# A change to a kernel

A Trainium2 kernel in raw Bass. Each change is traced through the code before it is run; then its result is given, and at the end why.

## The inputs

From the reference program:

~~~python
D_MODEL = 1024
BATCH = 1
SEQ = 1024
DEPTH = 1
GRID_W = 64
CTX_LEN = 256
D_MIX = D_MODEL
D_MLSTM = D_MIX // 2
D_CONV = D_MIX - D_MLSTM
M_HEADS = 4
V_DIM = D_MLSTM // M_HEADS
QK_DIM = V_DIM // 2
D_QK = M_HEADS * QK_DIM
N_GATES = 4 * M_HEADS
CHUNK = 128
CONV_WIDTH = 31
N_EXPERTS = 64
TOP_K = 8
D_EXPERT = D_MODEL // 4
D_SHARED = D_EXPERT
ROUTE_SCALE = 2.5
EXPERT_BLOCK = 128
EPS = 1e-6
IN_SPLITS = (D_QK, 2 * D_QK, 2 * D_QK + D_MLSTM, 2 * D_QK + 2 * D_MLSTM,
             2 * D_QK + 2 * D_MLSTM + N_GATES, 2 * D_QK + 2 * D_MLSTM + N_GATES + D_CONV)
D_IN = 2 * D_QK + 2 * D_MLSTM + N_GATES + 2 * D_CONV
CHUNK_2 = 64
LEFT_CHUNKS = 8
BAND = LEFT_CHUNKS + 1
ATTN_HEADS = 8
HEAD_DIM = 64
D_ATTN = ATTN_HEADS * HEAD_DIM
MAX_REL = 256
REL_FUTURE = CHUNK_2 - 1
N_REL = REL_FUTURE + MAX_REL + 1
D_SSM = D_MODEL // 2
SSM_GROUP = 16
SSM_GROUPS = D_SSM // SSM_GROUP
SSM_STATE = 64
STEP_MIN = 0.001
STEP_MAX = 0.1
N_BRANCH = 2
N_GROUPS = 4
TOP_K_2 = 2
def setup_inputs(seed=0):
    out = dict(first_inputs(seed))
    for name, value in second_inputs(seed + 1).items():
        if name != "x":
            out[name + "_2"] = value
    return out
def setup_inputs(seed=0):
    import zlib
    import numpy as np
    out = dict(_drawn_inputs(seed))
    spreads = {}
    factors = {'conv_ln_b': 2.819,
     'mix_norm_gain_2': 3.657,
     'b_gate_2': 8.0,
     'q_gain_2': 8.0,
     'k_gain_2': 5.985,
     'rel_bias_2': 5.44,
     'ssm_lambda_re_2': 64.0,
     'ssm_log_step_2': 18.887,
     'ssm_b_re_2': 31.728,
     'ssm_b_im_2': 24.624,
     'ssm_c_re_2': 28.848,
     'ssm_c_im_2': 24.952,
     'b_glu_2': 23.275,
     'group_bias_2': 46.705,
     'expert_bias_2': 33.413,
     'ssm_lambda_im_2': 6.289,
     'ffn_norm_gain_2': 4.721}
    for name, (base, spread) in spreads.items():
        noise = np.random.default_rng([zlib.crc32(name.encode()), seed]).standard_normal(out[name].shape)
        drawn = base * np.exp(spread * noise) if base else spread * noise
        out[name] = jnp.asarray(drawn.astype(out[name].dtype))
    for name, factor in factors.items():
        out[name] = (out[name] * factor).astype(out[name].dtype)
    return out
~~~

## The kernel

This version passes the check below. Parts that the changes do not touch are left out, as marked.

~~~python
import math
from contextlib import ExitStack
import concourse.bass as bass
from concourse import mybir
F32 = mybir.dt.float32
F32R = mybir.dt.float32r
I32 = mybir.dt.int32
ACT = mybir.ActivationFunctionType
ALU = mybir.AluOpType
AX_X = mybir.AxisListType.X
P = 128
D = 1024
KD = D // P
T = 1024
NT = T // P
CTX = 256
NC = CTX // P
# ... lines 18 to 22 left out
N_GT = 4 * H1
# ... lines 24 to 28 left out
GRID = 64
# ... lines 30 to 37 left out
        self.sem, self.n = nc.alloc_semaphore(name), 0
# ... lines 39 to 51 left out
    sb = lambda name, shape, dt=F32: nc.alloc_sbuf_tensor(name, shape, dt)
    s.psum = nc.alloc_psum_tensor("psum", [P, 8 * 512], F32)
    s.bank = [s.psum[:, i * 512:(i + 1) * 512] for i in range(8)]
# ... lines 55 to 70 left out
    s.hT = sb("hT", [P, KD, T])
# ... lines 72 to 80 left out
def sem(s, name):
    s.sems.append(s.nc.alloc_semaphore(name))
    return s.sems[-1]
# ... lines 84 to 87 left out
def here(s):
# ... lines 89 to 91 left out
class FirstNorm:
# ... lines 93 to 95 left out
        sb = lambda n: s.mixer.enter_context(s.nc.sbuf_tensor(n, [P, self.ALL], F32))
# ... lines 97 to 100 left out
        self.turned, self.moved_a, self.moved_v = (sem(s, f"norm_{x}") for x in ("turned", "moved_a", "moved_v"))
# ... lines 102 to 121 left out
    def inverse(self, dve, part):
        c, half = self.s.dve_c, self.part(part).stop // 2
# ... lines 124 to 136 left out
        act.activation(self.tile(i), self.tile(i), ACT.Copy, scale=self.rs[:, i:i + 1]).then_inc(self.scaled_a, 1)
# ... lines 138 to 142 left out
        to = s.hcT[:, k, :] if g == 0 else s.hT[:, k, (g - 1) * n:g * n]
# ... lines 144 to 300 left out
class LaterSections:
# ... lines 302 to 330 left out
    def multiply(self, act, q):
        s = self.s
        kh = q % 2
        act.wait_ge(self.ada_in[q % 2], 16 * (q // 2 + 1))
        for k in range(self.KH):
            n = self.KH * q + k
            if n >= 2:
                act.wait_ge(self.added, n - 1)
            act.activation(self.products[:, n % 2, :], self.slots[q % 2][:, k, :], ACT.Copy,
                           scale=s.cond[:, kh * self.KH + k, 0:1]).then_inc(self.product_ready, 1)
        act.wait_ge(self.product_ready, self.KH * (q + 1))
        act.sem_inc(self.ada_used, 1)
    def add(self, pool, q):
        j, kh = divmod(q, 2)
        to = self.part[:, j % 2, :]
        if kh == 0 and j >= 2:
            pool.wait_ge(self.tile_done, self.at[j - 2] + 1)
        for k in range(self.KH):
            n = self.KH * q + k
            pool.wait_ge(self.product_ready, n + 1)
            if kh == 0 and k == 0:
                pool.tensor_copy(to, self.products[:, n % 2, :]).then_inc(self.added, 1)
            else:
                pool.wait_ge(self.added, n)
                pool.tensor_tensor(to, to, self.products[:, n % 2, :], ALU.add).then_inc(self.added, 1)
    def tensor(self, pe, j, bank):
        s = self.s
        pe.wait_ge(self.added, 2 * self.KH * (j + 1))
        if (2 + j // 2) % 3 == 2:
            return pe.matmul(bank[:, :], s.ones[:, :], self.part[:, j % 2, :], start=True, stop=True)
        for m in range(4):
            last = pe.matmul(bank[:, m:m + 1], self.part[:, j % 2, m * P:(m + 1) * P], s.ones[:, 0:1], start=True, stop=True)
        return last
    def finish(self, dve, j, bank):
        s, c = self.s, self.s.dve_c
        section, half = 2 + j // 2, j % 2
# ... lines 367 to 392 left out
def stage_project(s):
# ... lines 394 to 396 left out
    place = []
# ... lines 398 to 400 left out
        place.append(count[kind in by_act])
    first = {kind: min(i for i, p in enumerate(plan) if p[0] == kind) for kind in ("qk", "v", "kt", "gt", "o", "ga", "gb")}
    last_of = {kind: max(i for i, p in enumerate(plan) if p[0] == kind) for kind in ("qk", "v", "kt", "gt", "o", "ga", "gb")}
    gated = [i for i, entry in enumerate(plan) if entry[0] == "ga"]
    with nc.sbuf_tensor("b_gt", [P, 2, N_GT], F32) as b_gt:
# ... lines 406 to 408 left out
        tile_done, moved_v, moved_a = sem(s, "proj_tile_done"), sem(s, "proj_moved_v"), sem(s, "proj_moved_a")
# ... lines 410 to 413 left out
        with nc.Block() as block, nc.sbuf_tensor("w_gt", [P, KD, N_GT], F32) as w_gt, \
                nc.sbuf_tensor("ada_part", [P, 2, 512], F32) as part, \
# ... lines 416 to 471 left out
            def _(dve):
# ... lines 473 to 489 left out
                for i, (kind, a, n) in enumerate(plan):
# ... lines 491 to 504 left out
                    if kind == "qk":
                        width = CTX if n == 2 else 512
                        bias = s.vec[:, VEC["b_qk"] + a:VEC["b_qk"] + a + 1]
                        moved = dve.tensor_scalar(s.qkT[:, a, n * 512:n * 512 + width], bank[:, 0:width], bias,
                                                  DK ** -0.5 if a >= 2 else 1.0, ALU.add, ALU.mult)
                    elif kind == "v":
                        moved = dve.tensor_tensor(s.v_aug[:, a, :, 0:DV], bank[:, :].rearrange("p (h v) -> p h v", h=H1),
                                                  b_v.rearrange("p (h v) -> p h v", h=H1), ALU.add)
                    elif kind == "gt":
                        moved = dve.tensor_tensor(s.gates[:, a, :], bank[:, 0:N_GT], b_gt[:, 0, :], ALU.add)
                    elif kind == "o":
# ... lines 516 to 519 left out
                        moved = dve.sem_inc(moved_v, 1)
                        dve.sem_inc(o_added, 1)
                        continue
                    else:
# ... lines 524 to 529 left out
                        moved = dve.scalar_tensor_tensor(to, bank[:, :].rearrange("p (r w) -> p r w", w=GRID), bias,
# ... lines 531 to 591 left out
        for to, g0 in ((V["LI"], 0), (V["FG"], H1)):
# ... lines 593 to 615 left out
    def tensor(self, pe, step, bank):
        s, flat, ET = self.s, self.flat, self.ET
        if step == 0:
            pe.wait_ge(self.lf_ready, 1)
            for i, w in enumerate((s.tri_le, s.tri_ge, s.ones)):
                last = pe.matmul(bank[:, i * P:i * P + NCOL], w[:, :], flat(self.V["FG"]), start=True, stop=True)
        elif step == 1:
            pe.wait_ge(self.e_ready, 1)
            last = pe.transpose(bank[0:NCOL, 0:P], flat(s.E), s.ident[:, :])
        elif step == 2:
            pe.wait_ge(self.scans_ready, 2)
            for d in range(2):
                last = pe.transpose(bank[:, d * P:d * P + NCOL], ET[:, 1 + d, :], s.ident[0:NCOL, 0:NCOL])
        else:
            pe.wait_ge(self.mt_ready, 1)
            last = pe.transpose(bank[0:NCOL, 0:P], flat(self.V["tmp"]), s.ident[:, :])
        return last
# ... lines 633 to 669 left out
    def load(self, sp, slot, c0, name, to=0, n=512):
# ... lines 671 to 686 left out
    sb = lambda name, shape: s.mixer.enter_context(nc.sbuf_tensor(name, shape, F32))
# ... lines 688 to 700 left out
def stage_mlstm(s):
# ... lines 702 to 716 left out
    with ExitStack() as stack:
        sb = lambda n, shape: stack.enter_context(nc.sbuf_tensor(n, shape, F32))
# ... lines 719 to 724 left out
        R = lambda ap: ap.bitcast(F32R)
# ... lines 726 to 734 left out
        with nc.Block() as block:
# ... lines 736 to 861 left out
            def _(dve):
# ... lines 863 to 898 left out
                for p, (j, d, k) in enumerate(pairs):
# ... lines 900 to 904 left out
                    if v >= 0:
# ... lines 906 to 914 left out
                        first = j < (bwd_tile(t) if not d else t + NC)
# ... lines 916 to 943 left out
def stage_mix(s):
    nc = s.nc
    N, NU = 512, NT // 2
    h_inv, h_root, h_ready, turned, moved_v, moved_a = (sem(s, f"x_{x}") for x in ("h_inv", "h_root", "h_ready", "turned", "moved_v", "moved_a"))
    half = lambda u, k: s.bank[4 + 2 * (u % 2) + k // 2][:, (k % 2) * 2 * P:(k % 2 + 1) * 2 * P]
    to_hT = lambda u, k: s.hT[:, k, u * 2 * P:(u + 1) * 2 * P]
    gain = lambda k: s.vec[:, VEC["norm_g"] + k:VEC["norm_g"] + k + 1]
    with nc.Block() as block:
# ... lines 952 to 983 left out
        def _(act):
            act.wait_ge(h_inv, 1)
            act.activation(s.hs[:, :], s.hs[:, :], ACT.Sqrt).then_inc(h_root, 1)
            for u in range(NU):
# ... lines 988 to 993 left out
                for k in range(2, H1):
                    act.activation(to_hT(u, k), half(u, k), ACT.Copy, scale=gain(k)).then_inc(moved_a, 1)
class OutNorm:
# ... lines 997 to 1002 left out
        sb = lambda n, shape, dt=F32: stack.enter_context(nc.sbuf_tensor(f"{name}_{n}", shape, dt))
# ... lines 1004 to 1020 left out
        self.done, self.moved, self.y_summed, self.y_inverted, self.y_rooted, self.y_scaled = (
            new(x) for x in ("done", "moved", "y_summed", "y_inverted", "y_rooted", "y_scaled"))
# ... lines 1023 to 1027 left out
        self.stored = [new(f"stored{i}") for i in range(self.SLOTS)]
# ... lines 1029 to 1034 left out
    R = staticmethod(lambda ap: ap.bitcast(F32R))
    split = staticmethod(lambda x: x.rearrange("p (q k) -> p k q", k=KD))
    whole = staticmethod(lambda x: x.rearrange("p (k q) -> p k q", k=KD))
    def wait_x(self, eng, t):
        if self.post is None:
            eng.wait_ge(self.moved, 2 * (t + 1))
# ... lines 1041 to 1045 left out
    def sync(self, sp):
# ... lines 1047 to 1067 left out
        for i in range(self.SLOTS):
            sp.wait_ge(self.stored[i], 16 * len(range(i, NT, self.SLOTS)))
    def store(self, sp, t):
        self.wait_normed(sp, t)
        sp.dma_start(self.rows_to[t * P:(t + 1) * P, :], self.y[:, t % self.SLOTS, :]).then_inc(self.stored[t % self.SLOTS], 16)
    def products(self, pe, i, ks):
        R = self.R
        t, n = divmod(i, 2)
        to = self.s.bank[i % 4]
# ... lines 1077 to 1100 left out
    def tensor(self, pe):
        s = self.s
        for r, column in enumerate(self.columns):
            for k in range(KD):
                last = pe.matmul(s.bank[4 + 2 * r + k // 4][:, (k % 4) * P:(k % 4 + 1) * P], column(k).to_broadcast([P, P]), s.ident[:, :],
                                 start=True, stop=True)
            last.then_inc(self.spread, 1)
        for k in range(0, KD, 2):
            pe.wait_ge(self.w_ready, k // 2 + 1)
            for q in range(2):
                pe.wait_ge(self.src_ready[q], k // 2 + 1)
            for i in range(4):
                last = self.products(pe, i, (k, k + 1))
                if k == KD - 2:
                    last.then_inc(self.done, 1)
        for t in range(2, NT + 1):
            if t < NT:
                for i in (2 * t, 2 * t + 1):
                    pe.wait_ge(self.moved, i - 3)
                    self.products(pe, i, range(KD)).then_inc(self.done, 1)
            if t >= self.LAG + 1:
                self.route(pe, t - self.LAG - 1)
            self.turn(pe, t - self.LAG)
        self.router.tensor_between(pe)
        self.turn(pe, NT - 1)
        self.route(pe, NT - 2)
        self.route(pe, NT - 1)
        self.router.tensor_behind(pe)
    def scalar(self, act):
        s, R = self.s, self.R
        act.wait_ge(self.spread, len(self.columns))
        if self.shift:
            act.activation(self.whole(self.shift_row[:, :]), self.split(s.psum[:, 3072:4096]), ACT.Copy).then_inc(self.shift_set, 1)
        for k in range(KD):
            act.activation(R(self.src_high[:, k, :]), self.src_T[:, k, :], ACT.Copy).then_inc(self.src_cut, 1)
            if k % 2 == 1:
                act.wait_ge(self.w_in[k // 2], 16)
                act.activation(R(self.w_high[:, k - 1:k + 1, :]), self.w[:, k - 1:k + 1, :], ACT.Copy).then_inc(self.w_cut, 1)
        def sum_y(t):
            act.wait_ge(self.moved, 2 * (t + 1))
# ... lines 1141 to 1153 left out
        def move(t):
            for h in range(2):
                act.wait_ge(self.turned, 2 * t + h + 1)
                act.activation(s.hT[:, 4 * h:4 * h + 4, t * P:(t + 1) * P], s.bank[4 + h].rearrange("p (k q) -> p k q", k=4), ACT.Copy).then_inc(self.turned_moved, 1)
# ... lines 1158 to 1180 left out
    def add(self, eng, t):
        if t < 2:
            eng.wait_ge(self.x_in, 16 * NT)
        eng.wait_ge(self.y_scaled, t + 1)
        x = self.s.x[:, t, :]
        eng.tensor_tensor(x, x, self.y[:, t % self.SLOTS, :], ALU.add).then_inc(self.added[t % 2], 1)
# ... lines 1187 to 1192 left out
    def take(self, dve, t):
        s = self.s
        for i in (2 * t, 2 * t + 1):
            dve.wait_ge(self.done, i + 1)
            if i % 2 == 0 and t >= self.SLOTS and self.post is not None:
                dve.wait_ge(self.turned, 2 * (t - self.SLOTS + 1))
                dve.wait_ge(self.stored[t % self.SLOTS], 16 * (t // self.SLOTS))
# ... lines 1200 to 1202 left out
            dve.tensor_tensor(to, s.bank[i % 4], other, ALU.add).then_inc(self.moved, 1)
# ... lines 1204 to 1208 left out
    def norm(self, dve, t):
        s = self.s
        dve.wait_ge(self.x_rooted, t + 1)
        if self.post is None and t >= self.SLOTS:
            dve.wait_ge(self.turned, 2 * (t - self.SLOTS + 1))
            dve.wait_ge(self.stored[t % self.SLOTS], 16 * (t // self.SLOTS))
# ... lines 1215 to 1274 left out
class Moe:
    def __init__(self, s, name, E, K, F, direct, acc=None, second=None):
        self.name, self.E, self.K, self.F = name, E, K, F
        self.NB = T * K // P + E
# ... lines 1279 to 1290 left out
    def hold_weights(self, s, buffers, w_gate, w_up, w_down):
# ... lines 1292 to 1294 left out
        self.gu_in = [sem(s, f"{self.name}_gu_in{r}") for r in range(self.RAW)]
# ... lines 1296 to 1315 left out
    def cut_high(self, act, e, r, ep):
        act.wait_ge(self.gu_in[r], 32 * (ep + 1))
        for part in (self.GATE, self.UP):
            at = (r % 2) * 4096 + part.start
            act.activation(self.high[:, at:at + 2048].bitcast(F32R), self.raw[r][:, part], ACT.Copy).then_inc(self.w_high, 1)
        act.wait_ge(self.dn_in[r], 16 * (ep + 1))
        act.activation(self.high_down[:, r * 2048:(r + 1) * 2048].bitcast(F32R), self.raw[r][:, self.DOWN], ACT.Copy).then_inc(self.w_high, 1)
    def cut_low(self, dve, e, r, i):
        part = (self.GATE, self.UP, self.DOWN)[i]
        at = r * 6144 + part.start
        hi = self.high_down[:, r * 2048:(r + 1) * 2048] if i == 2 else self.high[:, (r % 2) * 4096 + part.start:(r % 2) * 4096 + part.stop]
        dve.wait_ge(self.w_high, 3 * e + i + 1)
        dve.tensor_tensor(self.low[:, at:at + 2048].bitcast(F32R), self.raw[r][:, part], hi, ALU.subtract).then_inc(self.w_low, 1)
    def add_slot(self, s, r):
        self.raw.append(self.buffers.enter_context(s.nc.sbuf_tensor(f"{self.name}_raw{r}", [P, 6144], F32)))
    def load_gate_up(self, sp, e, r):
        for part, src in zip((self.GATE, self.UP), self.sources):
            sp.dma_start(self.raw[r][:, part], src[bass.ds(e, 1), :, :].rearrange("o (p k) f -> p (o k f)", p=P)).then_inc(self.gu_in[r], 16)
# ... lines 1334 to 1351 left out
class Router1:
    HALF = NT // 2
    def __init__(self, s, mo):
        self.s, self.mo, E = s, mo, mo.E
# ... lines 1356 to 1358 left out
        self.shared = Shared(s, mo)
    def hold(self, stack):
        E = self.mo.E
        sb = lambda n, shape: stack.enter_context(self.s.nc.sbuf_tensor(n, shape, F32))
# ... lines 1363 to 1370 left out
    def load_middle(self, sp, out):
        out.wait_kept(sp, 1)
        sp.wait_ge(out.scaled, 5)
        self.shared.load_gate_up(sp)
    def load_later(self, sp, out):
        out.wait_kept(sp, 2)
        sp.wait_ge(out.scaled, NT)
        self.shared.load_down(sp)
# ... lines 1379 to 1387 stand in the diff
            pe.wait_ge(self.w_in, 32)
        q = t % self.HALF
        for k in range(KD):
            last = pe.matmul(s.bank[6 + t // self.HALF][:, q * E:(q + 1) * E], s.hT[:, k, t * P:(t + 1) * P], self.w[:, k, :],
                             start=(k == 0), stop=(k == KD - 1))
        last.then_inc(self.logits_done, 1)
    def score_half(self, act, h):
        s, E, H = self.s, self.mo.E, self.HALF
        act.wait_ge(self.logits_done, H * (h + 1))
        act.activation(self.score[:, h * H:(h + 1) * H, :], s.bank[6 + h][:, 0:H * E].rearrange("p (t e) -> p t e", e=E), ACT.Sigmoid).then_inc(self.scored, 1)
    def scalar(self, act, t):
        if t == self.HALF:
# ... lines 1400 to 1407 left out
    def vector(self, dve, t):
        if t == self.HALF:
# ... lines 1410 to 1412 left out
            for i in range(self.HALF):
                self.choose(dve, i)
    def finish(self, dve):
        c = self.s.dve_c
        dve.wait_ge(self.scored, 2)
        for t in range(self.HALF, NT):
# ... lines 1419 to 1427 left out
def stage_dispatch(s, mo, gate, mask, start, idx, row_w, side=None):
    nc = s.nc
    E, K, NB, name = mo.E, mo.K, mo.NB, mo.name
# ... lines 1431 to 1433 left out
    R, CHUNKS = TC * K, ND // TC
    F = lambda ap: ap.bitcast(F32R)
    with ExitStack() as stack:
        sb = lambda n, shape, dt=F32: stack.enter_context(nc.sbuf_tensor(f"{name}_{n}", shape, dt))
        key, blocks, before = sb("key", [P, NT, E]), sb("blocks", [P, E]), sb("before", [P, NT + 1, E])
        ends, base, keys = sb("ends", [P, E + 1]), sb("base", [P, E]), sb("keys", [P, NT, 8])
        tok_i, col_i = sb("tok_i", [P, NT], I32), sb("col_i", [P, P], I32)
        tok, col = sb("tok", [P, NT]), sb("col", [P, P])
        place, of_block = sb("place", [P, R]), sb("of_block", [P, R])
        weight, weight_high, weight_low = sb("weight", [P, R]), sb("weight_high", [P, R]), sb("weight_low", [P, R])
        found, value = sb("found", [P, R, E]), sb("value", [P, R, 3, NB])
        if side:
            here = nc.alloc_sbuf_tensor_at(f"{name}_here", [P, R, P], F32, offset=side.y_at)
            in_block = nc.alloc_sbuf_tensor_at(f"{name}_in_block", [P, R, NB], F32, offset=side.y_at + 8 * D)
        else:
            here, in_block = sb("here", [P, R, P]), sb("in_block", [P, R, NB])
        if TL:
            dest, pair, hit = sb("dest", [P, TL, K], I32), sb("pair", [P, TL, K, 3]), sb("hit", [P, E])
            empty_i, empty, back = sb("empty_i", [P, P], I32), sb("empty", [P, P, 3]), sb("back", [P, P, 3])
            keys_ready, empty_ready, table_set, scattered, read_back = (
                sem(s, f"{name}_{x}") for x in ("keys_ready", "empty_ready", "table_set", "scattered", "read_back"))
        ranks_done, direct_ready, direct_used, turned, iotas, idx_set, blank, first_out = (
            sem(s, f"{name}_{x}") for x in ("ranks_done", "direct_ready", "direct_used", "tab_turned", "iotas", "idx_set", "blank", "first_out"))
        lists = s.bank[0][:, 0:3 * NB]
        with nc.Block() as block:
            @block.gpsimd
            def _(pool):
                pool.iota(tok_i[:, :], pattern=[[P, NT]], base=0, channel_multiplier=1).then_inc(iotas, 1)
                pool.iota(col_i[:, :], pattern=[[1, P]], base=0, channel_multiplier=0).then_inc(iotas, 1)
                if TL:
                    pool.iota(empty_i[:, :], pattern=[[0, P]], base=T, channel_multiplier=0).then_inc(iotas, 1)
                    pool.wait_ge(table_set, 16)
                    for t in range(TL):
                        pool.wait_ge(keys_ready, t + 1)
                        for k in range(K):
                            pool.indirect_dma_start(mo.table, bass.IndirectOffsetOnAxis(ap=dest[:, t, k:k + 1], axis=0),
                                                    pair[:, t, k, :], None, bounds_check=NB * P - 1).then_inc(scattered, 16)
# ... lines 1471 to 1475 left out
            def _(sp):
                if TL:
                    sp.wait_ge(empty_ready, 1)
                    sp.dma_start(mo.table.rearrange("(b s) c -> b (s c)", s=P),
# ... lines 1480 to 1491 stand in the diff
                    pe.wait_ge(direct_ready, q + 1)
                    for j in range(R):
                        last = pe.matmul(lists, F(here[:, j, :]), F(value[:, j, :, :].rearrange("p c b -> p (c b)")),
                                         start=(q == 0 and j == 0), stop=(q == CHUNKS - 1 and j == R - 1 and not TL))
                    last.then_inc(direct_used, 1)
# ... lines 1497 to 1510 stand in the diff
                        last = pe.matmul(lists[:, n * NB:(n + 1) * NB], back[0:NB, :, c], s.ident[0:NB, 0:NB], start=False, stop=(n == 1))
                    last.then_inc(turned, 1)
                if side:
                    side.down(pe, side.EARLY, 2 * NT)
            @block.scalar
            def _(act):
                act.activation(mo.landing[:, :].rearrange("p (a n) -> p a n", n=P), s.ones[:, :].rearrange("p (o n) -> p o n", o=1).to_broadcast([P, 2 * D // P, P]),
# ... lines 1518 to 1524 stand in the diff
            def _(dve):
                c = s.dve_c
                over_k = lambda x: x.rearrange("p t (o e) -> p t o e", o=1).to_broadcast([P, TC, K, E])
# ... lines 1528 to 1530 left out
                def direct(q):
# ... lines 1532 to 1537 left out
                    c.link(dve, dve.tensor_scalar(place[:, :].rearrange("p (t k) -> p t k", k=K), keys[:, tiles, 0:K], -1.0, None, ALU.add))
                    c.then(dve.tensor_tensor(by_tile, by_tile, over_k(gate[:, tiles, :]), ALU.mult))
                    c.link(dve, dve.tensor_scalar(of_block[:, :], place[:, :], -63.5, 1.0 / P, ALU.add, ALU.mult))
# ... lines 1541 to 1543 left out
                    c.then(dve.scalar_tensor_tensor(place[:, :], of_block[:, :], -float(P), place[:, :], ALU.mult, ALU.add))
                    c.link(dve, dve.tensor_copy(F(weight_high[:, :]), weight[:, :]))
                    c.then(dve.tensor_tensor(weight_low[:, :], weight[:, :], weight_high[:, :], ALU.subtract))
                    c.link(dve, dve.tensor_tensor(in_block[:, :, :], columns(NB), along(of_block[:, :], NB), ALU.is_equal))
                    if q:
                        dve.wait_ge(direct_used, q)
                    c.then(dve.tensor_tensor(F(value[:, :, 0, :].rearrange("p (t k) b -> p t k b", k=K)), in_block[:, :, :].rearrange("p (t k) b -> p t k b", k=K),
# ... lines 1551 to 1554 left out
                    dve.tensor_tensor(F(here[:, :, :]), columns(P), along(place[:, :], P), ALU.is_equal).then_inc(direct_ready, 1)
# ... lines 1556 to 1582 left out
                for t in range(TL):
                    c.link(dve, dve.max(keys[:, t, :], key[:, t, :]))
                    c.then(dve.tensor_scalar(dest[:, t, :], keys[:, t, 0:K], -1.0, None, ALU.add))
                    for k in range(K):
# ... lines 1587 to 1605 stand in the diff
                c.then(dve.memset(idx[:, 0:2], T))
                c.then(dve.memset(idx[:, NB + 2:NB + 5], T))
                c.then(dve.tensor_scalar(idx[:, 2:NB + 2], lists[:, 0:NB], 0.0 if TL else float(T), None, ALU.add))
                c.then(dve.memset(row_w[:, 0:2], 0.0))
                c.link(dve, dve.tensor_copy(row_w[:, 2:NB + 2], lists[:, NB:2 * NB]))
                dve.sem_inc(idx_set, 1)
                c.then(dve.tensor_tensor(row_w[:, 2:NB + 2], lists[:, 2 * NB:3 * NB], row_w[:, 2:NB + 2], ALU.add))
                c.wait(dve)
# ... lines 1614 to 1619 stand in the diff
                        mo.cut_low(dve, 0, 0, i)
def stage_experts(s, mo, start, idx, row_w):
    nc = s.nc
    E, F, NB, name = mo.E, mo.F, mo.NB, mo.name
    KF = F // P
    R = lambda ap: ap.bitcast(F32R)
    with ExitStack() as stack:
        sb = lambda n, shape, dt=F32: stack.enter_context(nc.sbuf_tensor(f"{name}_{n}", shape, dt))
# ... lines 1628 to 1634 left out
        hid_high, hid_low = sb("hid_high", [P, KF, P]), sb("hid_low", [P, KF, P])
        is_now = [sb(f"is_now{q}", [P, 1], I32) for q in range(2)]
        gathered, added = mo.gathered, [sem(s, f"{name}_added{q}") for q in range(2)]
        rows_in, moved, y_free = (sem(s, f"{name}_{n}") for n in ("rows_in", "rows_moved", "y_free"))
        turned, xh_ready, xl_ready = (sem(s, f"{name}_{x}") for x in ("turned", "xh_ready", "xl_ready"))
        gu_done, silu_ready, hid_ready, hid_turned = (sem(s, f"{name}_{x}") for x in ("gu_done", "silu_ready", "hid_ready", "hid_turned"))
        hh_ready, hl_ready, down_done, y_ready = (sem(s, f"{name}_{x}") for x in ("hh_ready", "hl_ready", "down_done", "y_ready"))
# ... lines 1642 to 1651 left out
        def experts(eng, one):
            with eng.Fori(0, E // 4 - 1) as ep:
                end = None
                for b in range(4):
                    end = one(4 * ep + b, b, ep, False, end)
            end = None
            for b in range(4):
                end = one(E - 4 + b, b, E // 4 - 1, b == 3, end)
        with nc.Block() as block:
            @block.sync
            def _(sp):
                for e in range(2, RAW):
                    mo.load(sp, e, e)
                with sp.Fori(1, E // 4) as ep:
                    for b in range(4):
                        after = first_block(sp, 4 * ep + b - 3)
                        sp.wait_ge(gu_done, after + HEAD)
                        mo.load_gate_up(sp, 4 * ep + b, b)
                        sp.wait_ge(down_done, after + 1 + HEAD)
                        mo.load_down(sp, 4 * ep + b, b)
                if mo.follow:
                    after = first_block(sp, E - RAW + 1)
                    sp.wait_ge(down_done, after + 1 + HEAD)
                    mo.follow(sp, mo.raw_at)
            @block.gpsimd
            def _(pool):
# ... lines 1678 to 1698 left out
                pool.wait_ge(moved, 1)
                mo.gather(pool, idx, 2, 0)
                free_y(0, 1)
                end = first_block(pool, E)
                pairs = end >> 1
                with pool.Fori(0, pairs) as j:
                    for q in range(2):
                        g = 2 * j + q
                        pool.wait_ge(moved, g + 2)
# ... lines 1708 to 1721 left out
            def _(pe):
# ... lines 1723 to 1730 left out
                def down(g, r):
                    pe.wait_ge(y_ready, g + 1)
                    pe.wait_ge(hh_ready, g + 1)
                    pe.wait_ge(hl_ready, g + 1)
                    for f in range(KF):
                        for n in range(2):
                            w_hi = R(high_down[:, bass.ds(r * 2048 + (f * D + n * 512), 512)])
                            w_lo = R(low[:, bass.ds(r * 6144 + (4096 + f * D + n * 512), 512)])
                            pe.matmul(by[n][:, :], R(hid_high[:, f, :]), w_hi, start=(f == 0), stop=False)
                            pe.matmul(by[n][:, :], R(hid_high[:, f, :]), w_lo, start=False, stop=False)
                            last = pe.matmul(by[n][:, :], R(hid_low[:, f, :]), w_hi, start=False, stop=(f == KF - 1))
                    last.then_inc(down_done, 1)
                def one(g, e, b):
# ... lines 1744 to 1753 left out
                    last.then_inc(gu_done, 1)
                    pe.wait_ge(moved, g + 2)
# ... lines 1756 to 1758 left out
                    pe.wait_ge(hid_ready, g + 1)
# ... lines 1760 to 1772 left out
                pe.wait_ge(moved, 1)
# ... lines 1774 to 1777 left out
            def _(act):
                def take(g, i):
                    act.wait_ge(turned, 2 * g + i + 1)
                    act.activation(R(xg_high[:, 4 * i:4 * i + 4, :]), bx[i].rearrange("p (k n) -> p k n", k=4), ACT.Copy).then_inc(xh_ready, 1)
                def weigh(g):
                    act.wait_ge(down_done, g + HEAD)
                    act.wait_ge(y_free, g + 1)
                    act.activation(y_blk[:, bass.ds((g & 1) * D, D)], both_y, ACT.Copy, scale=row_w[:, bass.ds(g, 1)]).then_inc(y_ready, 1)
                def take_hidden(g):
                    act.wait_ge(hid_turned, g + HEAD)
                    act.activation(R(hid_high[:, :, :]), bh[:, 0:F].rearrange("p (k n) -> p k n", k=KF), ACT.Copy).then_inc(hh_ready, 1)
                def one(g):
                    weigh(g)
                    take_hidden(g)
                    act.wait_ge(gu_done, g + 1 + HEAD)
                    act.activation(silu[:, :], bgu[:, 0:F], ACT.Silu).then_inc(silu_ready, 1)
# ... lines 1794 to 1806 left out
                act.activation(y_blk[:, :].rearrange("p (a n) -> p a n", n=P), s.ones[:, :].rearrange("p (o n) -> p o n", o=1).to_broadcast([P, 2 * D // P, P]),
                               ACT.Copy, scale=0.0).then_inc(y_zero, 1)
# ... lines 1809 to 1811 left out
                end = first_block(act, E)
# ... lines 1813 to 1816 left out
            def _(dve):
# ... lines 1818 to 1821 left out
                def place(g):
                    dve.wait_ge(rows_in, g + 1)
                    dve.wait_ge(turned, 2 * g)
                    dve.tensor_copy(xg[:, :], landing[:, bass.ds((g & 1) * D, D)]).then_inc(moved, 1)
                def take_hidden(g):
                    dve.wait_ge(hh_ready, g + 1)
                    dve.tensor_tensor(R(hid_low[:, :, :]), bh[:, 0:F].rearrange("p (k n) -> p k n", k=KF), hid_high[:, :, :], ALU.subtract).then_inc(hl_ready, 1)
                def one(g):
                    take_hidden(g)
                    dve.wait_ge(silu_ready, g + 1)
                    dve.tensor_tensor(hid[:, :], bgu[:, F:2 * F], silu[:, :], ALU.mult).then_inc(hid_ready, 1)
                    take(g + 1, 0)
                    take(g + 1, 1)
                    place(g + 2)
                def expert(e, b, ep, last, lo):
                    mo.cut_low(dve, e, b, 2)
                    if not last:
                        for i in range(2):
                            mo.cut_low(dve, e + 1, (b + 1) % 4, i)
# ... lines 1841 to 1846 left out
                dve.tensor_copy(xg[:, :], landing[:, 0:D]).then_inc(moved, 1)
                dve.memset(bh, 0.0).then_inc(banks_zero, 1)
                take(0, 0)
                take(0, 1)
                dve.memset(both_y, 0.0).then_inc(banks_zero, 1)
                place(1)
                experts(dve, expert)
# ... lines 1854 to 1867 stand in the diff
        self.silu, self.hid = tensor("sh_silu", [P, 2, 512]), tensor("sh_hid", [P, self.KF, T])
        self.y_at = -(-self.s.nc.sbuf_base // 32) * 32
        self.y = tensor("sh_y", [P, self.Y, D])
    def load_gate_up(self, sp):
        A = self.s.A
        for i, n in enumerate(("ws_gate", "ws_up")):
            src = A[n][0].rearrange("(p k) f -> p k f", p=P)
# ... lines 1875 to 1899 stand in the diff
            pe.wait_ge(self.down_in, 16)
        for i in range(first, end):
            t, n = divmod(i, 2)
# ... lines 1903 to 1909 stand in the diff
            last.then_inc(self.down_done, 1)
    def scalar(self, act):
        for i in range(2 * self.KF):
            act.wait_ge(self.gu_done, 2 * i + 1)
            if i >= 2:
                act.wait_ge(self.hid_ready, i - 1)
            act.activation(self.silu[:, i % 2, :], self.s.bank[2 + 2 * (i % 2)], ACT.Silu).then_inc(self.silu_ready, 1)
    def multiply(self, dve, i):
        n, f = divmod(i, self.KF)
        dve.wait_ge(self.gu_done, 2 * i + 2)
# ... lines 1920 to 1931 stand in the diff
    s.first_weights = FirstWeights(s)
    mo.follow = s.first_weights.load
    gain, shift = (lambda k: s.mod[:, 3, k, 0:1]), (lambda k: s.mod[:, 2, k, 0:1])
    x_kept = nc.dram_tensor("x1_kept", (T, D), F32, kind="Internal").ap()
    router = Router1(s, mo)
    stage_out(s, "out_1", router, src_T=s.hT, src_low=s.hT_cut, w_src=A["w_out"][0], x_src=A["x"][0], gain=gain, shift=shift, rows_to=mo.rows,
              keep=x_kept, post=0, bias_src=A["b_out"][0:1, :])
    with ExitStack() as tables:
        tab = lambda name, shape, dt: tables.enter_context(nc.sbuf_tensor(name, shape, dt))
        start = tab("start1", [P, mo.E + 1], I32)
        idx = tab("idx1", [P, mo.NB + 5], I32)
        row_w = tab("row_w1", [P, mo.NB + 2], F32)
        mo.hold_weights(s, tables, A["we_gate"][0], A["we_up"][0], A["we_down"][0])
        with ExitStack() as routing:
            router.shared.hold(routing)
            stage_dispatch(s, mo, router.gate, router.mask, start, idx, row_w, router.shared)
# ... lines 1948 to 1959 left out
GG = GRP // 2
# ... lines 1961 to 1966 left out
class RelativeBias:
    LO = P - 1 - FUTURE
    def __init__(self, s, stack):
# ... lines 1970 to 1974 left out
        self.rel_in, self.ext_ready, self.stored, self.loaded = (sem(s, f"b_{x}") for x in ("rel_in", "ext_ready", "stored", "loaded"))
    def load(self, sp):
        sp.dma_start(self.row[:, self.LO:self.LO + N_REL], self.s.A["rel_bias_2"][0]).then_inc(self.rel_in, 16)
    def store(self, sp):
        sp.wait_ge(self.ext_ready, 2)
        sp.dma_start(self.ext.ap(), self.row[:, :]).then_inc(self.stored, 16)
    def spread(self, sp):
        sp.wait_ge(self.stored, 16)
# ... lines 1983 to 2000 left out
        sb = lambda name, shape: stack.enter_context(s.nc.sbuf_tensor(name, shape, F32))
# ... lines 2002 to 2027 left out
    def add(self, dve, o, a, b):
        self.s.dve_c.link(dve, dve.tensor_tensor(o, a, b, ALU.add))
# ... lines 2030 to 2079 left out
    def tensor(self, pe):
        pe.wait_ge(self.spread, 1)
        pe.wait_ge(self.ins, 48)
        for i in range(3):
            last = pe.transpose(self.s.bank[4][:, i * GG:(i + 1) * GG], self.lam[:, i, :], self.s.ident[0:GG, 0:GG])
        last.then_inc(self.lam_turned, 1)
        pe.wait_ge(self.c_in, 16 * 2 * GG)
        for i in range(4):
            last = pe.transpose(self.s.bank[5][:, i * P:(i + 1) * P], self.X[:, i, :], self.s.ident[:, :])
        last.then_inc(self.c_turned, 1)
# ... lines 2090 to 2172 left out
class BlockEntry:
    Y = 4
# ... lines 2175 to 2209 left out
        self.normed, self.turned, self.moved_v, self.moved_a = (new(x) for x in ("normed", "turned", "moved_v", "moved_a"))
    R = staticmethod(lambda ap: ap.bitcast(F32R))
# ... lines 2212 to 2220 left out
    def sync(self, sp):
        s, A = self.s, self.s.A
        w_src = A["w_in_2"][0].rearrange("(k p) n -> p k n", p=P)
        def load_acc(t):
            if t >= self.Y:
                sp.wait_ge(self.tile_turned, 2 * (t - self.Y + 1))
            elif t >= 2:
                sp.wait_ge(self.joined, t - 1)
            sp.dma_start(self.slot(t), self.acc[0][t * P:(t + 1) * P, :]).then_inc(self.acc_in[t % self.Y], 16)
# ... lines 2230 to 2270 left out
        s, R = self.s, self.R
        i, rows = g * NT + t, slice(t * P, (t + 1) * P)
        to = s.bank[i % 4]
# ... lines 2274 to 2286 left out
    def tensor(self, pe):
        s = self.s
        for t in range(NT + 1):
            if t < NT:
                self.turn_tile(pe, t)
            if t >= 1:
                self.product(pe, 0, t - 1)
        for g in (1, 2):
            for t in range(NT):
                if (g, t) == (1, 2):
                    self.ssm.tensor(pe)
                self.product(pe, g, t)
        for i in range(16):
            g, m, n = i // 8, (i % 8) // 2, i % 2
            if i % 8 == 0:
                pe.wait_ge(self.normed, g + 1)
            if i >= 4:
                pe.wait_ge((self.moved_v, self.moved_a)[i % 2], (i - 4) // 2 + 1)
            for t in range(4):
                last = pe.transpose(s.bank[4 + i % 4][:, t * P:(t + 1) * P], self.toks[g][:, n * 4 + t, m * P:(m + 1) * P], s.ident[:, :])
            last.then_inc(self.turned, 1)
    def gpsimd(self, pool):
        for t in range(2, NT):
            pool.wait_ge(self.acc_in[t % self.Y], 16 * (t // self.Y + 1))
            pool.dma_start(self.slot(t), self.acc[1][t * P:(t + 1) * P, :], accum_op=ALU.add).then_inc(self.acc_all[t % self.Y], 16)
# ... lines 2312 to 2322 left out
    def add(self, eng, t):
        eng.wait_ge(self.x_in[t], 16)
        eng.wait_ge(self.y_scaled, t + 1)
        x = self.s.x[:, t, :]
        eng.tensor_tensor(x, x, self.slot(t), ALU.add).then_inc(self.added[t % 2], 1)
    def cut_weights(self, act, g):
        for h in range(2):
# ... lines 2330 to 2333 left out
            act.activation(self.R(self.w_high[g][:, 4 * h:4 * h + 4, :]), self.w_raw[g][:, 4 * h:4 * h + 4, :], ACT.Copy).then_inc(self.w_cut, 1)
# ... lines 2335 to 2341 left out
        s, R, sums = self.s, self.R, self.sums
# ... lines 2343 to 2399 left out
    def vector(self, dve):
        s, R, sums, ssm = self.s, self.R, self.sums, self.ssm
# ... lines 2402 to 2426 left out
        def low_weights(g, halves=(0, 1)):
            for h in halves:
                dve.wait_ge(self.w_cut, 2 * g + h + 1)
                half = slice(4 * h, 4 * h + 4)
# ... lines 2431 to 2527 left out
        sb = lambda name, shape: stack.enter_context(s.nc.sbuf_tensor(name, shape, F32))
# ... lines 2529 to 2533 left out
        self.turned_a, self.turned_v, self.moved_a, self.moved_v = (sem(s, f"t_{x}") for x in ("turned_a", "turned_v", "moved_a", "moved_v"))
# ... lines 2535 to 2594 left out
    def tensor(self, pe):
        self.score(pe, 0)
        for p in range(self.PAIRS):
            i, j = divmod(p, 4)
            if j == 1 and i >= 1:
                self.turn_inverse(pe, i - 1)
                pe.wait_ge(self.inv_moved, i)
            if p + 1 < self.PAIRS:
                self.score(pe, p + 1)
            self.turn(pe, 2 * p)
            if p >= 1:
                self.attend(pe, p - 1)
            self.turn(pe, 2 * p + 1)
        self.attend(pe, self.PAIRS - 1)
        self.turn_inverse(pe, NT - 1)
# ... lines 2610 to 2709 left out
        sb = lambda name, shape: ctx.enter_context(nc.sbuf_tensor(name, shape, F32))
# ... lines 2711 to 2722 left out
def stage_ssm(s, t, yT, br):
# ... lines 2724 to 2726 left out
    WT, TM, MG, R, SP, U, UT = (t[n] for n in ("WT", "TM", "MG", "R", "SP", "U", "UT"))
    U_in = U[:, :].rearrange("p (g j c) -> p g j c", g=GRP, j=L2)
    Y = U[:, :].rearrange("p (t n) -> p t n", t=L2)
# ... lines 2730 to 2738 left out
    half = lambda b: slice(b * GG // 2, (b + 1) * GG // 2)
# ... lines 2740 to 2918 left out
            def add(m):
                dve.wait_ge(y_done, m + 1)
                dve.wait_ge(within_moved, m + 5)
                for i in (m, m + 4):
                    dve.tensor_tensor(by_group(i), bank_by_group(i), by_group(i), ALU.add).then_inc(y_ready, 1)
# ... lines 2924 to 2965 left out
        sb = lambda name, shape: ctx.enter_context(nc.sbuf_tensor(name, shape, F32))
# ... lines 2967 to 2969 left out
        t["R"] = sb("ssm_R", [P, 2, GG, NCH])
        stage_ssm(s, t, yT, br)
class Branches:
    HALF = T // 2
    def __init__(self, s, yaT, yaT_at, ysT, at):
# ... lines 2975 to 2978 left out
        place = lambda name, shape, skip: nc.alloc_sbuf_tensor_at(name, shape, F32, offset=at + skip)
# ... lines 2980 to 2990 left out
def stage_branches(s, br, mT):
    nc, HALF = s.nc, Branches.HALF
    UNITS = 2 * KD
    R = lambda ap: ap.bitcast(F32R)
# ... lines 2995 to 3134 left out
        self.s, self.mo, self.gate, self.mask = s, mo, gate, mask
        self.w_in, self.logits_done, self.to_exp, self.exped = (sem(s, f"q_{x}") for x in ("w_in", "logits_done", "to_exp", "exped"))
    def hold(self, stack):
        sb = lambda n, shape: stack.enter_context(self.s.nc.sbuf_tensor(n, shape, F32))
# ... lines 3139 to 3157 left out
    def tensor(self, pe, t):
        s, NL = self.s, self.NL
        if t == 0:
            pe.wait_ge(self.w_in, 64)
        for k in range(KD):
            last = pe.matmul(s.bank[6][:, t * NL:(t + 1) * NL], s.hT[:, k, t * P:(t + 1) * P], self.w[:, k, :],
                             start=(k == 0), stop=(k == KD - 1))
        last.then_inc(self.logits_done, 1)
# ... lines 3166 to 3221 left out
    mo = Moe(s, "moe2", E2, TOP2, F2, NT, acc=s.out[0])
# ... lines 3223 to 3281 left out
~~~

## The check

Each version is built for the chip and then run in the instruction-level simulator with its race detector on. The run must end, and the outputs must be finite and agree with the reference within bounds. A version can fail by a data race, a semaphore race, a deadlock, NaN or inf, wrong values, a read of memory that it has not written, or a refusal by the build. The simulator fills memory that was never written with NaN and refuses most reads of bytes that still belong to an earlier tile. The race detector takes semaphore waits and drains, with what follows from them, as order. Queue order serves between TensorE's matmuls and transposes, except in the row-tile case below; on another engine it does not order a compute instruction's write after an earlier compute instruction's read, whatever the distance. It also counts as data races, when nothing orders them, two engines on one PSUM bank and 32-partition quadrant, reads included; two matmuls from different row tiles of one tiling mode into one bank and quadrant; and two Pool instructions in which different Q7 cores both read or both write the same 16 partitions, the cores being counted from each operand's start partition. A wait on an engine's compute instruction covers its earlier compute instructions. Most reads of SBUF or PSUM bytes last written under another tensor's name are refused, padding included.

## Change 1, to the kernel above

~~~diff
--- before.py
+++ after.py
@@ -1379,9 +1379,9 @@
     def tensor_between(self, pe):
         pe.wait_ge(self.out.moved, 2 * NT)
         pe.wait_ge(self.shared.gu_in, 32)
-        self.shared.half(pe, 0, 0)
+        self.shared.gate_up(pe, 0, 0)
     def tensor_behind(self, pe):
-        self.shared.half(pe, 0, 1)
+        self.shared.gate_up(pe, 0, 1)
     def tensor(self, pe, t):
         s, E = self.s, self.mo.E
         if t == 0:
@@ -1480,12 +1480,15 @@
                                  empty[0:NB, :, :].rearrange("b s c -> b (s c)")).then_inc(table_set, 16)
                 for e in range(2):
                     mo.load(sp, e, e)
+                if side:
+                    side.store(sp, 0, NT // 2)
                 if TL:
                     sp.wait_ge(scattered, 16 * TL * K)
                     sp.dma_start(back[0:NB, :, :].rearrange("b s c -> b (s c)"),
                                  mo.table.rearrange("(b s) c -> b (s c)", s=P)).then_inc(read_back, 16)
                 if side:
-                    side.store(sp)
+                    side.store(sp, NT // 2, NT)
+                    side.wait_stored(sp)
             @block.tensor
             def _(pe):
                 def add(q):
@@ -1497,14 +1500,18 @@
                 pe.matmul(s.bank[0][:, 0:NT * E], s.tri_le[:, :], mask[:, :, :].rearrange("p t e -> p (t e)"), start=True, stop=True)
                 pe.matmul(s.bank[1][:, 0:NT * E], s.ones[:, :], mask[:, :, :].rearrange("p t e -> p (t e)"), start=True, stop=True).then_inc(ranks_done, 1)
                 if side:
-                    side.gate_up(pe, 1, 3)
-                add(0)
-                if side:
-                    side.gate_up(pe, 3, 4)
+                    for i in range(1, 4):
+                        side.gate_up(pe, i, 0)
+                        if i == 3:
+                            add(0)
+                        side.gate_up(pe, i, 1)
+                    side.down(pe, 0, side.HALF)
+                else:
+                    add(0)
                 for q in range(1, CHUNKS):
                     add(q)
                 if side:
-                    side.down(pe, 0, side.EARLY)
+                    side.down(pe, side.HALF, side.EARLY)
                 if TL:
                     pe.wait_ge(read_back, 16)
                     for n, c in enumerate((0, 2)):
@@ -1518,7 +1525,8 @@
                                ACT.Copy, scale=0.0).then_inc(blank, 1)
                 if side:
                     side.scalar(act)
-                    act.wait_ge(side.gu_done, 4 * side.KF)
+                    for i in range(side.HALF):
+                        side.move_act(act, i)
                     act.wait_ge(direct_ready, CHUNKS)
                 mo.cut_high(act, 0, 0, 0)
             @block.vector
@@ -1587,19 +1595,15 @@
                         c.link(dve, dve.scalar_tensor_tensor(hit[:, :], key[:, t, :], keys[:, t, k:k + 1], gate[:, t, :],
                                                              ALU.is_equal, ALU.mult, accum_out=pair[:, t, k, 2:3]))
                     dve.sem_inc(keys_ready, 1)
-                    if t == 2:
-                        side.multiply(dve, 0)
+                    if t % 2 == 1:
+                        side.multiply(dve, t // 2)
                 for q in range(CHUNKS):
                     direct(q)
-                    if side and q == 0:
-                        side.multiply(dve, 1)
+                    if side:
+                        side.multiply(dve, 2 + q)
                 if side:
-                    side.multiply(dve, 2)
-                    side.multiply(dve, 3)
-                    for i in range(side.EARLY):
+                    for i in range(side.HALF, side.EARLY):
                         side.move(dve, i)
-                        if i in side.CUTS:
-                            mo.cut_low(dve, 0, 0, side.CUTS.index(i))
                     dve.wait_ge(turned, 1)
                 else:
                     dve.wait_ge(direct_used, CHUNKS)
@@ -1614,6 +1618,8 @@
                 if side:
                     for i in range(side.EARLY, 2 * NT):
                         side.move(dve, i)
+                        if i in side.CUTS:
+                            mo.cut_low(dve, 0, 0, side.CUTS.index(i))
                 else:
                     dve.wait_ge(first_out, 1)
                     for i in range(2):
@@ -1854,14 +1860,15 @@
                 take_hidden(first_block(dve, E))
 class Shared:
     KF, Y = F1 // P, 4
-    CUTS = (8, 10)
-    EARLY = 12
+    CUTS = (11, 13)
+    HALF = NT
+    EARLY = HALF + 2
     def __init__(self, s, mo):
         self.s, self.mo = s, mo
         self.ws = s.x[:, 1:5, :].rearrange("p a n -> p (a n)").rearrange("p (i k f) -> p i k f", i=2, k=KD)
         self.wsd = s.x[:, 5:5 + self.KF, :]
-        self.gu_in, self.down_in, self.gu_done, self.silu_ready, self.hid_ready, self.down_done, self.moved = (
-            sem(s, f"sh_{x}") for x in ("gu_in", "down_in", "gu_done", "silu_ready", "hid_ready", "down_done", "moved"))
+        self.gu_in, self.down_in, self.gu_done, self.silu_ready, self.hid_ready, self.down_done, self.moved_a, self.moved_v = (
+            sem(s, f"sh_{x}") for x in ("gu_in", "down_in", "gu_done", "silu_ready", "hid_ready", "down_done", "moved_a", "moved_v"))
         self.stored = [sem(s, f"sh_stored{i}") for i in range(self.Y)]
     def hold(self, buffers):
         tensor = lambda n, shape: buffers.enter_context(self.s.nc.sbuf_tensor(n, shape, F32))
@@ -1875,25 +1882,27 @@
             sp.dma_start(self.ws[:, i, :, :], src).then_inc(self.gu_in, 16)
     def load_down(self, sp):
         sp.dma_start(self.wsd[:, :, :], self.s.A["ws_down"][0].rearrange("(k p) d -> p k d", p=P)).then_inc(self.down_in, 16)
-    def store(self, sp):
-        for t in range(NT):
-            sp.wait_ge(self.moved, 2 * (t + 1))
+    def wait_moved(self, eng, i):
+        if i < self.HALF:
+            eng.wait_ge(self.moved_a, i + 1)
+        else:
+            eng.wait_ge(self.moved_v, i + 1 - self.HALF)
+    def store(self, sp, first, end):
+        for t in range(first, end):
+            self.wait_moved(sp, 2 * t + 1)
             sp.dma_start(self.mo.acc[t * P:(t + 1) * P, :], self.y[:, t % self.Y, :]).then_inc(self.stored[t % self.Y], 16)
+    def wait_stored(self, sp):
         for slot in range(self.Y):
             sp.wait_ge(self.stored[slot], 16 * NT // self.Y)
-    def half(self, pe, i, g):
+    def gate_up(self, pe, i, g):
         s = self.s
         n, f = divmod(i, self.KF)
+        if i >= 2:
+            pe.wait_ge(self.hid_ready, i - 1)
         for k in range(KD):
             last = pe.matmul(s.bank[2 + 2 * (i % 2) + g], self.ws[:, g, k, f * P:(f + 1) * P], s.hT[:, k, n * 512:(n + 1) * 512],
                              start=(k == 0), stop=(k == KD - 1))
         last.then_inc(self.gu_done, 1)
-    def gate_up(self, pe, first, end):
-        for i in range(first, end):
-            if i >= 2:
-                pe.wait_ge(self.hid_ready, i - 1)
-            for g in range(2):
-                self.half(pe, i, g)
     def down(self, pe, first, end):
         s, KF = self.s, self.KF
         if first == 0:
@@ -1903,7 +1912,7 @@
             if t % 4 == 0:
                 pe.wait_ge(self.hid_ready, KF * (t // 4 + 1))
             if i >= 2:
-                pe.wait_ge(self.moved, i - 1)
+                self.wait_moved(pe, i - 2)
             for f in range(KF):
                 last = pe.matmul(s.bank[6 + i % 2], self.hid[:, f, t * P:(t + 1) * P], self.wsd[:, f, n * 512:(n + 1) * 512],
                                  start=(f == 0), stop=(f == KF - 1))
@@ -1920,12 +1929,19 @@
         dve.wait_ge(self.silu_ready, i + 1)
         dve.tensor_tensor(self.hid[:, f, n * 512:(n + 1) * 512], self.s.bank[3 + 2 * (i % 2)], self.silu[:, i % 2, :],
                           ALU.mult).then_inc(self.hid_ready, 1)
+    def place(self, i):
+        t, n = divmod(i, 2)
+        return self.y[:, t % self.Y, n * 512:(n + 1) * 512], self.s.bank[6 + i % 2]
+    def move_act(self, act, i):
+        to, bank = self.place(i)
+        act.wait_ge(self.down_done, i + 1)
+        act.activation(to, bank, ACT.Copy).then_inc(self.moved_a, 1)
     def move(self, dve, i):
-        t, n = divmod(i, 2)
+        t = i // 2
+        to, bank = self.place(i)
         dve.wait_ge(self.down_done, i + 1)
-        if t >= self.Y:
-            dve.wait_ge(self.stored[t % self.Y], 16 * (t // self.Y))
-        dve.tensor_copy(self.y[:, t % self.Y, n * 512:(n + 1) * 512], self.s.bank[6 + i % 2]).then_inc(self.moved, 1)
+        dve.wait_ge(self.stored[t % self.Y], 16 * (t // self.Y))
+        dve.tensor_copy(to, bank).then_inc(self.moved_v, 1)
 def ffn1(s):
     nc, A = s.nc, s.A
     mo = Moe(s, "moe1", E1, TOP1, F1, 4, second=s.second_sum)
~~~

### Trace

1. Hunks in order.
 - Router: `tensor_between` and `tensor_behind` call `gate_up(pe, 0, g)` in place of `half`. Banks 2 and 3, `gu_done`.
 - Dispatch, sync: `store(sp, 0, NT // 2)` moves ahead of the `scattered` wait; tiles 4 to 7 and `wait_stored` come after the read back.
 - Dispatch, tensor: gate and up groups 1 to 3 with `add(0)` between the halves of group 3, then `down(pe, 0, side.HALF)`, then `add(1)` onward, then `down` up to `EARLY`.
 - Dispatch, scalar: the `gu_done` wait becomes eight `move_act` calls, placed before `act.wait_ge(direct_ready, CHUNKS)`.
 - Dispatch, vector: `multiply` calls are spread out; only moves 8 and 9 come before `turned`; the `cut_low` calls go to the late loop.
 - `Shared`: `CUTS = (11, 13)`, `HALF = 8`, `EARLY = 10`, `moved` split into `moved_a` and `moved_v`, and new `wait_moved`, `place` and `move_act`.

2. Sizes. `mo` for moe1 is built with `direct` 4, and NT is 8. The spacing in `in_block = ...offset=side.y_at + 8 * D` is 8192 bytes, which is `here` at R * 128 * 4 when R = 16. With K = 8 (TOP_K) this gives TC = 2, and four direct tiles give CHUNKS = 2, TL = 4. The lines that set TC are left out, but the new `multiply` calls agree: t = 1 and 3 give groups 0 and 1, q = 0 and 1 give groups 2 and 3. All four groups are multiplied once.

3. Router calls. Group 0 has i = 0, so the new `hid_ready` wait is not taken. It leads to the same matmuls and two `gu_done` increments as before. Nothing changes there.

4. Can the new tensor order lock up? After the router `gu_done` is 2. PE runs group 1 (gu_done 4). Group 2 waits `hid_ready` 1, from `multiply(0)` after t = 1. Group 3's first half waits `hid_ready` 2, from `multiply(1)` after t = 3, and that needs gu_done 4 and silu 2. ACT's silu 1 needs gu_done 3. Then `add(0)` waits `direct_ready` 1, and DVE gets there through `direct(0)` with nothing owed by PE. `multiply(2)` needs gu_done 6, already issued. `direct(1)` needs `direct_used` 1 from `add(0)`. `multiply(3)` needs gu_done 8, which follows `add(0)` in PE order. No cycle so far.

5. The down part. `down(0, 8)` waits `hid_ready` 2 at t = 0. For i = 2 it waits `moved_a` 1, and for i = 7 `moved_a` 6. ACT supplies these after silu 3, whose wait is gu_done 7. For i = 8 PE waits `hid_ready` 4 and `moved_a` 7; for i = 10 it waits `moved_v` 1, from move 8. Move 8 waits `stored[0]` at 16, from the first store, which waits `moved_a` 2. DVE reaches `turned` after moves 8 and 9, and PE issues the turn after `down(8, 10)`. SP's read back needs only `scattered` once stores 0 to 3 are issued. No deadlock appears. The final stored counts are 16 * 8 // 4 = 32, two stores per slot.

6. PSUM in the same stretch. Moves read banks 6 and 7, written only by `down`. Matmul i waits for move i - 2 on whichever engine did it, so each bank is free. Groups use banks 2 to 5, with `hid_ready` freeing the bank pair. `add` uses bank 0. This is sound.

7. What else lives in the bytes that `move_act` writes? `self.y_at = -(-self.s.nc.sbuf_base // 32) * 32` is followed by `self.y = tensor("sh_y", [P, self.Y, D])`, so `y` covers y_at to y_at + 16384. `here` is placed at `offset=side.y_at` and `in_block` at `side.y_at + 8 * D`. Slots 0 and 1 of `y` are therefore `here`, and slots 2 and 3 fall on `in_block`. The question is whether both chunks are finished with these bytes before ACT writes the first output.

8. ACT's waits. After `side.scalar(act)` comes `move_act(act, 0)`, which waits only `down_done` 1. `act.wait_ge(direct_ready, CHUNKS)` stands after all eight moves. `down_done` 1 comes from PE behind `add(0)`, so it implies `direct_ready` 1 and the end of chunk 0's reads. PE's `hid_ready` 2 wait is met by `multiply(1)`, which precedes `direct(0)`. Silu 3 waits `hid_ready` 2 also. So at the time of move 0 nothing establishes that DVE has passed `direct(1)`.

9. DVE's side. `direct(1)` writes `in_block` through `c.link(...is_equal)` and then `here` through `dve.tensor_tensor(F(here[:, :, :]), ...).then_inc(direct_ready, 1)`. Its visible wait is `direct_used` 1, met by `add(0)`. It does not wait for `moved_a`. The wait in `multiply(2)` just before it is silu 3 and gu_done 6, both earlier than any move. Hence ACT's write of y[:, 0, 0:512], the first 2048 bytes of `here`, and DVE's chunk 1 write of `here` have no ordering in either direction. Two unordered writes to SBUF are a race on every schedule.

10. Could a later wait on PE order it after the fact? PE runs `add(1)` only after `down(0, 8)`, whose last wait is `moved_a` 6. So slots 0, 1 and the first two thirds of the moves are done before PE reads `here` for chunk 1, and either the one-hot data or the shared output can be destroyed. Moves 6 and 7 (slot 3) also race with `in_block` of chunk 1. The store of tile 0, after `moved_a` 2, reads slot 0 while DVE may write `here` there. Previously every move ran on DVE after both `direct` calls, and PE's `down` came after all `add` calls; that protection is gone.

11. Remaining places. The removed `gu_done` 8 wait in front of `cut_high` is covered: move 7 waits `down_done` 8, behind group 3 in PE order. `cut_low` at i = 11 and 13 waits `w_high` 1 and 2, which ACT gives after `direct_ready` 2, with no dependence on the late moves. `move` now waits `stored` unconditionally, but is used only for i >= 8, where t // 4 is 1. No fault there.

12. Weighing. The certain fault is the aliasing of `y` with `here` and `in_block` under chunk 1. The second of the two writes, ACT's or DVE's, meets the race before any reader sees bytes of another tensor's name, so the race should precede the refused read and any wrong values. The forecast is a data race on SBUF, with a read of foreign bytes as the less likely first report.

Verdict before the run: it fails with a data race (chance of passing: 3 in 100).

### Result

The version failed with a data race.

~~~text
RaceCondition: Single-core race (core 0)
WRITE(moe1_here_4952) without proper synchronization with prior op WRITE(sh_y) which is Activation instruction #394, but this WRITE is only synchronized with Activation instructions through #392.
Prior Instruction I-5260 : ACT Activation wait:S[sh_down_done]>=1 out=[dt.float32@sh_y_set:[[4096, 128], [1, 512]]] in=[dt.float32@psum_set+3072:[[4096, 128], [1, 512]], 0, 1, 0] func=ActivationFunctionType.Copy  update:S[sh_moved_a]++1
Current Instruction I-5492 : DVE TensorTensor wait:S[dve_own]>=559 out=[dt.float32r@moe1_here_4952_set:[[2048, 128], [1, 2048]]] in=[dt.float32@moe1_col_set:[[128, 128], [0, 16], [1, 128]], dt.float32@moe1_place_set:[[16, 128], [1, 16], [0, 128]]] op=AluOpType.is_equal  update:S[moe1_direct_ready]++1
~~~

## Trying a fix

Step 9 found it: Activation #394, the first `move_act`, writes `sh_y` after `sh_down_done` 1, while DVE writes `moe1_here_4952`, synchronized only through #392. `down` must follow every `add`; waiting on ACT alone would deadlock against PE's `moved_a` waits. This covers `in_block` too.

~~~diff
--- before.py
+++ after.py
@@ -1506,5 +1506,4 @@
                             add(0)
                         side.gate_up(pe, i, 1)
-                    side.down(pe, 0, side.HALF)
                 else:
                     add(0)
@@ -1512,5 +1511,5 @@
                     add(q)
                 if side:
-                    side.down(pe, side.HALF, side.EARLY)
+                    side.down(pe, 0, side.EARLY)
                 if TL:
                     pe.wait_ge(read_back, 16)
~~~

`down_done` 1 now follows `add(1)`, which waited `direct_ready` 2, so chunk 1's writes and reads of `here` and `in_block` precede every ACT move. `direct(1)` needs only `direct_used` 1 and work issued before it, so no cycle appears. Counts stay the same, and the eight ACT moves and early stores remain. The remaining risk is a second fault in omitted lines, such as an overlap of the later `cut_low` writes. Chance of passing: 88 in 100.

The patched version passed the check.

The patched version passed, which confirms the order on PE but was not run on a chip. The patch cures the fault. It gives up the overlap of early `down` products with chunk 1.

"`down` must follow every `add`" is too strong: `down(pe, 0, 2)` could precede `add(1)` if ACT waited `direct_used` 2 first. "waiting on ACT alone would deadlock" holds for that count, not for `direct_ready` 2, which would leave `add(1)` reading overwritten bytes.

## Why change 1 failed

In the kernel before the change, every move ran on DVE behind both `direct` calls, and PE's `down` came after every `add`.

The rule that decides the case is in the Trainium skill's "Trainium Architecture — The Big Picture": engines synchronise only through semaphores, and unsynced access to the same memory is a real hazard. A chip could corrupt the one-hot data or the shared output (not run).

The trace in hindsight. The forecast was right. Steps 7 to 9 decided it: the shared bytes, move 0's only wait, and `direct(1)` without a wait for `moved_a`.

Step 10 has two slips. "the first two thirds of the moves are done": `moved_a` 6 of eight moves is three quarters, covering slots 0 to 2. "Moves 6 and 7 (slot 3) also race with `in_block`" leaves out moves 4 and 5, whose slot 2 begins at `in_block`'s offset, 8192 bytes in.

Step 2 inferred TC from the offset, because the lines that set it are left out; the message's 2048 elements confirm R = 16. The patched version keeps `here` and `in_block` in the bytes of `y` and orders the accesses. Its pass shows no deadlock or PSUM race in the simulator with `down` behind `add(1)`.

To carry over. When work is moved earlier or to another engine, list the tensors whose bytes overlap those it reads or writes, also where they start at another offset. For each access to those bytes that conflicts with the moved one, find the waits, direct or through other engines, that order the two.
